# A change to a kernel

A Trainium2 kernel in Tile. Each change is traced through the code before it is run; then its result is given, and at the end why.

## The inputs

From the reference program:

~~~python
D_MODEL = 2048
BATCH = 1
SEQ = 256
DEPTH = 2
N_MIXERS = 2
NORM_EPS = 1e-6
SSD_EXPAND = 2
SSD_D_INNER = SSD_EXPAND * D_MODEL
SSD_HEAD_DIM = 64
SSD_N_HEADS = SSD_D_INNER // SSD_HEAD_DIM
SSD_N_GROUPS = 8
SSD_HEADS_PER_GROUP = SSD_N_HEADS // SSD_N_GROUPS
SSD_D_STATE = 128
SSD_CONV_WIDTH = 4
SSD_CHUNK = 128
SSD_CONV_DIM = SSD_D_INNER + 2 * SSD_N_GROUPS * SSD_D_STATE
SSD_IN_DIM = SSD_D_INNER + SSD_CONV_DIM + SSD_N_HEADS
DA_N_HEADS = 16
DA_HEAD_DIM = D_MODEL // DA_N_HEADS // 2
DA_V_DIM = 2 * DA_HEAD_DIM
Q_BLOCK = 128
D_FF = -(-8 * D_MODEL // (3 * 256)) * 256
kernel_name = "hybrid_ssd_diffattn_sandwich"
_drawn_inputs = setup_inputs
def setup_inputs(seed: int = 0) -> dict:
    key = jax.random.key(seed)
    ks = jax.random.split(key, 24)
    n_ssd = (DEPTH + 1) // 2
    n_att = DEPTH // 2
    f32 = jnp.float32
    def nrm(k, shape, scale):
        return jax.random.normal(k, shape, f32) * scale
    def gain(k, shape):
        return 1.0 + 0.02 * jax.random.normal(k, shape, f32)
    dt = jnp.exp(jax.random.uniform(ks[12], (n_ssd, SSD_N_HEADS), f32)
                 * (math.log(0.1) - math.log(0.001)) + math.log(0.001))
    return {
        "x": jax.random.normal(ks[0], (BATCH, SEQ, D_MODEL), f32),
        "norm_mix_pre": gain(ks[1], (DEPTH, D_MODEL)),
        "norm_mix_post": gain(ks[2], (DEPTH, D_MODEL)),
        "norm_ffn_pre": gain(ks[3], (DEPTH, D_MODEL)),
        "norm_ffn_post": gain(ks[4], (DEPTH, D_MODEL)),
        "ffn_w_gate": nrm(ks[5], (DEPTH, D_MODEL, D_FF), D_MODEL ** -0.5),
        "ffn_w_up": nrm(ks[6], (DEPTH, D_MODEL, D_FF), D_MODEL ** -0.5),
        "ffn_w_down": nrm(ks[7], (DEPTH, D_FF, D_MODEL), D_FF ** -0.5),
        "ssd_w_in": nrm(ks[8], (n_ssd, D_MODEL, SSD_IN_DIM), D_MODEL ** -0.5),
        "ssd_conv_w": nrm(ks[9], (n_ssd, SSD_CONV_WIDTH, SSD_CONV_DIM), SSD_CONV_WIDTH ** -0.5),
        "ssd_conv_b": nrm(ks[10], (n_ssd, SSD_CONV_DIM), 0.02),
        "ssd_dt_bias": dt + jnp.log(-jnp.expm1(-dt)),
        "ssd_a_log": jnp.log(jax.random.uniform(ks[11], (n_ssd, SSD_N_HEADS), f32, 1.0, 16.0)),
        "ssd_d": gain(ks[13], (n_ssd, SSD_N_HEADS)),
        "ssd_norm": gain(ks[14], (n_ssd, SSD_D_INNER)),
        "ssd_w_out": nrm(ks[15], (n_ssd, SSD_D_INNER, D_MODEL), SSD_D_INNER ** -0.5),
        "da_w_qkv": nrm(ks[16], (n_att, D_MODEL, 3 * D_MODEL), D_MODEL ** -0.5),
        "da_lambda_q1": nrm(ks[17], (n_att, DA_HEAD_DIM), 0.1),
        "da_lambda_k1": nrm(ks[18], (n_att, DA_HEAD_DIM), 0.1),
        "da_lambda_q2": nrm(ks[19], (n_att, DA_HEAD_DIM), 0.1),
        "da_lambda_k2": nrm(ks[20], (n_att, DA_HEAD_DIM), 0.1),
        "da_subln": gain(ks[21], (n_att, DA_V_DIM)),
        "da_w_out": nrm(ks[22], (n_att, D_MODEL, D_MODEL), D_MODEL ** -0.5),
    }
def setup_inputs(seed=0):
    import zlib
    import numpy as np
    out = dict(_drawn_inputs(seed))
    spreads = {}
    factors = {'norm_ffn_post': 3.293,
     'ssd_d': 10.078,
     'da_lambda_k1': 11.421,
     'da_lambda_q2': 4.13,
     'da_lambda_k2': 6.134,
     'da_subln': 40.672}
    for name, (base, spread) in spreads.items():
        noise = np.random.default_rng([zlib.crc32(name.encode()), seed]).standard_normal(out[name].shape)
        drawn = base * np.exp(spread * noise) if base else spread * noise
        out[name] = __import__('jax').numpy.asarray(drawn.astype(out[name].dtype))
    for name, factor in factors.items():
        out[name] = (out[name] * factor).astype(out[name].dtype)
    return out
~~~

## The kernel

This version passes the check below.

~~~python
import math
from collections import deque
from contextlib import ExitStack
import concourse.bass as bass
import concourse.tile as tile
from concourse import mybir
from concourse._compat import with_exitstack
from concourse.masks import make_causal_mask, make_identity, make_upper_triangular
F32 = mybir.dt.float32
F32R = mybir.dt.float32r
AF = mybir.ActivationFunctionType
ALU = mybir.AluOpType
AX = mybir.AxisListType
P = 128
S = 256
NT = 2
D = 2048
KD = D // P
DI = 4096
NH = 64
FF = 5632
NFC = FF // 512
EPS = 1e-6
LAMBDA_INIT = 0.8 - 0.6 * math.exp(-0.3)
NEG = -1e30
WARM = 15
LAG = 4
LAG2 = 2
SEVEN = (2, 4, 6)
PARTS = [((10, 0, 1), (20, 0, 21, 1, 2, 3), {0: (21,), 2: (21, 2)}),
         ((2, 3, 4, 5), (4, 5, 8, 6, 9, 7, 10, 11), {0: (6, 7), 2: (6, 7)}),
         ((6, 7, 8, 9), (12, 13, 16, 14, 17, 15, 18, 19), {0: (14, 15)})]
@with_exitstack
def trunk_kernel(ctx, tc, x_rows, x_cols, vec_cols, vec64, post_rows, lam_rows,
                 w_zxbc, w_dt, w_so, w_qkv, w_ao,
                 w_g0, w_u0, w_d0, w_g1, w_u1, w_d1, out):
    nc = tc.nc
    PSUM = bass.MemoryType.PSUM
    const = ctx.enter_context(tc.tile_pool(name="const", bufs=1))
    small = ctx.enter_context(tc.tile_pool(name="small", bufs=2))
    gapp = ctx.enter_context(tc.tile_pool(name="gapp", bufs=1))
    gap1 = gapp.tile([P, 40], F32, name="gap1")
    nc.gpsimd.memset(gap1, 0.0)
    mpool = ctx.enter_context(tc.tile_pool(name="mpool", bufs=2))
    actp = ctx.enter_context(tc.tile_pool(name="actp", bufs=8))
    rawp = ctx.enter_context(tc.tile_pool(name="rawp", bufs=3))
    ssd_ctx = ExitStack()
    hlA = ssd_ctx.enter_context(tc.tile_pool(name="hlA", bufs=4))
    accp = ctx.enter_context(tc.tile_pool(name="accp", bufs=4, space=PSUM))
    auxp = ctx.enter_context(tc.tile_pool(name="auxp", bufs=4, space=PSUM))
    dramp = ctx.enter_context(tc.tile_pool(name="dramp", bufs=1, space=bass.MemoryType.DRAM))
    def aux(name):
        return auxp.tile([P, 512], F32, tag="aux", name=name)
    ident = const.tile([P, P], F32, name="ident")
    make_identity(nc, ident)
    cols = const.tile([P, vec_cols.shape[1]], F32, name="cols")
    nc.scalar.dma_start(cols, vec_cols)
    o = 0
    def take(n):
        nonlocal o
        o += n
        return cols[:, o - n:o]
    pre_cols = [take(KD) for _ in range(4)]
    ssd_norm = take(DI // P)
    subln = take(1)
    dsk = take(DI // P)
    conv_b = take(48)
    conv_w = take(48 * 4).rearrange("p (c k) -> p c k", k=4)
    mhalf = const.tile([P, 1], F32, name="mhalf")
    nc.vector.memset(mhalf, -0.5)
    table = const.tile([P, 1], F32, name="table")
    nc.scalar.activation(table, mhalf, AF.Exp)
    def rstd_of(ss, n, name, eps=EPS):
        w = ss.shape[1]
        ms = small.tile([P, w], F32, tag=f"ms{w}", name=f"ms_{name}", bufs=4)
        nc.vector.tensor_scalar(ms, ss, 1.0 / n, eps, op0=ALU.mult, op1=ALU.add)
        r = small.tile([P, w], F32, tag=f"rs{w}", name=f"rs_{name}", bufs=6)
        e = mhalf if w == 1 else mhalf.to_broadcast([P, w])
        nc.gpsimd.tensor_tensor(r, ms, e, op=ALU.pow)
        return r
    gap0 = const.tile([P, 88], F32, name="gap0")
    nc.gpsimd.memset(gap0, 0.0)
    xT = [const.tile([P, 4, 2, S], F32R, name=f"xT{n}") for n in range(4)]
    xT_hi, xT_lo = [x[:, :, 0] for x in xT], [x[:, :, 1] for x in xT]
    def x_stat(kt, t):
        sl = slice(t * P, (t + 1) * P)
        return xT_hi[kt // 4][:, kt % 4, sl], xT_lo[kt // 4][:, kt % 4, sl]
    hl = [hlA, 2]
    seq = [0]
    pending = deque()
    deep = [False, 0]
    def raw_tile():
        deep[1] += 1
        if deep[0] and deep[1] % 5 in (1, 3):
            return mpool.tile([P, 4, 512], F32, tag="m", name="rawm")
        return rawp.tile([P, 4, 512], F32, tag="raw", name="raw")
    def load(src):
        raw = rawp.tile([P, 4, 512], F32, tag="raw", name="raw")
        nc.sync.dma_start(raw, src)
        return raw
    def prep(raw, scale=None):
        i = seq[0]
        seq[0] += 1
        w = raw.shape[1]
        hi = hl[0].tile([P, w, 512], F32R, tag="hi", name=f"hi{i}")
        lo = hl[0].tile([P, w, 512], F32R, tag="lo", name=f"lo{i}")
        if scale is None:
            nc.scalar.copy(hi, raw)
            nc.vector.tensor_tensor(lo, raw, hi.bitcast(F32), op=ALU.subtract)
        else:
            for j in range(w):
                nc.scalar.activation(hi[:, j], raw[:, j], AF.Copy, scale=scale[j])
                nc.vector.scalar_tensor_tensor(lo[:, j], raw[:, j], scale[j], hi[:, j].bitcast(F32),
                                               op0=ALU.mult, op1=ALU.subtract)
        return hi, lo
    def halves(src, scale=None, raw=None):
        raw = load(src) if raw is None else raw
        w = hl[1]
        for e in range(0, 4, w):
            hi, lo = prep(raw[:, e:e + w], scale and scale[e:e + w])
            for k in range(0, w, 2):
                yield hi[:, k:k + 2], lo[:, k:k + 2]
    deferred = []
    step_no = [0]
    def later(k, fn):
        at = step_no[0] + k
        i = len(deferred)
        while i and deferred[i - 1][0] > at:
            i -= 1
        deferred.insert(i, (at, fn))
    def tick():
        step_no[0] += 1
        while deferred and deferred[0][0] <= step_no[0]:
            deferred.pop(0)[1]()
    def lookup(dct, key):
        while key not in dct:
            deferred.pop(0)[1]()
        return dct[key]
    def flush(keep=0):
        while len(pending) > keep:
            pending.popleft()()
    def mv(blocks, stat, evac, lag, scale=None, loaded=()):
        acc = {}
        last = 2 * len(blocks) - 1
        def run(i, t, hi, lo):
            if i == 0:
                acc[t] = accp.tile([P, 512], F32, tag="acc", name="acc")
            for j in range(2):
                xh, xl = stat(i, j, t)
                for q, (a, b) in enumerate(((xh, hi), (xh, lo), (xl, hi))):
                    nc.tensor.matmul(acc[t], a, b[:, j], start=(i == 0 and j == 0 and q == 0),
                                     stop=(i == last and j == 1 and q == 2))
            if i == last:
                evac(t, acc[t])
        for b, src in enumerate(blocks):
            raw = loaded[b] if b < len(loaded) else None
            sc = scale(2 * b) + scale(2 * b + 1) if scale else None
            for i, (hi, lo) in enumerate(halves(src, sc, raw), 2 * b):
                run(i, 0, hi, lo)
                pending.append(lambda i=i, hi=hi, lo=lo: run(i, 1, hi, lo))
                flush(lag)
                tick()
    def ws(blocks, evac):
        flush()
        acc = [accp.tile([P, 512], F32, tag="acc", name="acc") for _ in range(4)]
        last = 2 * len(blocks) - 1
        for i, (hi, lo) in enumerate(h for src in blocks for h in halves(src)):
            for ct in range(4):
                cs = slice(ct * P, (ct + 1) * P)
                for j in range(2):
                    kt = i * 2 + j
                    x = xT[kt // 4][:, kt % 4]
                    nc.tensor.matmul(acc[ct], hi[:, j, cs], x.rearrange("p a s -> p (a s)"),
                                     start=(i == 0 and j == 0), stop=False)
                    nc.tensor.matmul(acc[ct][:, :S], lo[:, j, cs], x[:, 0], start=False,
                                     stop=(i == last and j == 1))
                if i == last:
                    evac(ct, acc[ct][:, :S], acc[ct][:, S:])
            tick()
    def pair(blocks, stat, seven, form, done):
        flush()
        acc = {}
        end = len(blocks) - 1
        def mm(k, st, hi, lo, last):
            first = k not in acc
            if first:
                acc[k] = (auxp.tile([P, 512], F32, tag="aux", name="cp") if isinstance(k, str) else
                          accp.tile([P, 512], F32, tag="acc", name="acc"))
            for q, (a, b) in enumerate(((st[0], hi), (st[0], lo), (st[1], hi))):
                nc.tensor.matmul(acc[k], a, b, start=first and q == 0, stop=last and q == 2)
        ss = {}
        for kp, src in enumerate(blocks):
            raw = raw_tile()
            for c in range(2):
                nc.sync.dma_start(raw[:, 2 * c:2 * c + 2], src[c])
            if kp in seven:
                nc.gpsimd.dma_start(raw[:, 0:1], src[0][:, 1:2], accum_op=ALU.add)
            if kp not in seven:
                hi, lo = prep(raw)
                for t in range(NT):
                    for c, e in ((0, 2), (1, 0)):
                        for j in range(2):
                            mm((t, c), stat(kp, j, t), hi[:, e + j], lo[:, e + j], kp == end and j == 1)
                        if kp == end:
                            done(t, c, acc[(t, c)], ss)
                    tick()
                continue
            last = kp == seven[-1]
            hi, lo = prep(raw[:, 1:4])
            nc.vector.tensor_tensor(raw[:, 2], raw[:, 2], raw[:, 0], op=ALU.add)
            nc.vector.tensor_tensor(raw[:, 3], raw[:, 3], raw[:, 2], op=ALU.add)
            nc.vector.tensor_tensor(raw[:, 1], raw[:, 2], raw[:, 1], op=ALU.subtract)
            sh, sl = prep(raw)
            mm("p1", stat(kp, 0, 0), hi[:, 1], lo[:, 1], last)
            mm((0, 0), stat(kp, 1, 0), hi[:, 2], lo[:, 2], False)
            mm((0, 1), form(kp, 3), hi[:, 0], lo[:, 0], False)
            tick()
            mm("p6", form(kp, 2), sh[:, 2], sl[:, 2], last)
            mm("p5", form(kp, 0), sh[:, 1], sl[:, 1], last)
            mm("p7", form(kp, 1), sh[:, 0], sl[:, 0], last)
            mm((1, 0), stat(kp, 1, 1), sh[:, 3], sl[:, 3], False)
            tick()
            if last:
                s1, u, w, x = (t512(n) for n in ("s1", "su", "sw", "sx"))
                nc.scalar.copy(s1, acc["p1"])
                nc.vector.tensor_tensor(u, acc["p6"], s1, op=ALU.subtract)
                nc.vector.tensor_tensor(w, acc["p5"], u, op=ALU.add)
                nc.vector.tensor_tensor(u, acc["p7"], u, op=ALU.add)
                nc.vector.tensor_tensor(x, acc["p7"], w, op=ALU.add)
                ss.update({(0, 0): (s1, ALU.add), (0, 1): (w, ALU.add), (1, 0): (u, ALU.subtract), (1, 1): (x, ALU.add)})
    def split(dst_hi, dst_lo, src):
        nc.scalar.copy(dst_hi, src)
        nc.vector.tensor_tensor(dst_lo, src, dst_hi.bitcast(F32), op=ALU.subtract)
    def act_piece(src, name, scale=None):
        pt = aux(f"pt_{name}").rearrange("p (a b) -> p a b", a=4)
        for j in range(4):
            nc.tensor.transpose(pt[:, j], src[:, j * P:(j + 1) * P], ident)
        hi = actp.tile([P, 4, P], F32R, tag="acth", name=f"ah_{name}")
        lo = actp.tile([P, 4, P], F32R, tag="actl", name=f"al_{name}")
        if scale is None:
            split(hi, lo, pt)
        else:
            nc.scalar.activation(hi, pt, AF.Copy, scale=scale)
            nc.vector.scalar_tensor_tensor(lo, pt, scale, hi.bitcast(F32), op0=ALU.mult, op1=ALU.subtract)
        return hi, lo
    def row_sumsq(dst, src, junk):
        nc.scalar.activation(junk, src, AF.Square, accum_out=dst)
    def make_rstd_bc(dst, rs, diag):
        dgs = [diag() for _ in range(NT)]
        for t in range(NT):
            nc.gpsimd.tensor_scalar(dgs[t], ident, rs[t], None, op0=ALU.mult)
        def spread():
            pb = aux("pb")
            for t in range(NT):
                nc.tensor.matmul(pb[:, t * P:(t + 1) * P], ones, dgs[t], start=True, stop=True)
            nc.vector.tensor_copy(dst, pb[:, :S])
        return spread
    ones = const.tile([P, P], F32, name="ones")
    nc.gpsimd.memset(ones, 1.0)
    rstd_bc = const.tile([P, S], F32, name="rstd_bc")
    s4 = ssd_ctx.enter_context(tc.tile_pool(name="s4", bufs=5))
    s2 = ssd_ctx.enter_context(tc.tile_pool(name="s2", bufs=8))
    s1 = ssd_ctx.enter_context(tc.tile_pool(name="s1", bufs=2))
    pw_ = aux("pwarm")
    for _ in range(WARM):
        nc.tensor.matmul(pw_[:, :P], ones, ones, start=True, stop=True)
    z0_raw, xcs = [], []
    for k2 in range(KD // 2):
        if k2 % 4 == 0:
            xc4 = mpool.tile([P, 4, 2, S], F32, tag="m", name="xc")
        xcs.append(xc4[:, k2 % 4])
        nc.sync.dma_start(xcs[k2], x_cols[:, 2 * k2:2 * k2 + 2])
        if k2 < 6:
            if k2 % 2 == 0:
                z0_raw.append(rawp.tile([P, 4, 512], F32, tag="raw", name="raw"))
            ks = slice(k2 % 2 * 2, k2 % 2 * 2 + 2)
            nc.sync.dma_start(z0_raw[-1][:, ks], w_zxbc[0, k2 // 2][:, ks])
    x_made = set()
    def x_first(kt):
        if kt in x_made:
            return
        x_made.add(kt)
        xc = xcs[kt // 2][:, kt % 2]
        sc = pre_cols[0][:, kt:kt + 1]
        h = xT_hi[kt // 4][:, kt % 4]
        nc.scalar.activation(h, xc, AF.Copy, scale=sc)
        nc.vector.scalar_tensor_tensor(xT_lo[kt // 4][:, kt % 4], xc, sc, h.bitcast(F32),
                                       op0=ALU.mult, op1=ALU.subtract)
    def x_first_stat(i, j, t):
        x_first(2 * i + j)
        return x_stat(2 * i + j, t)
    dts = {}
    def dt_load():
        dts["raw"] = rawp.tile([P, KD, NH], F32, tag="raw", name="dtraw")
        nc.sync.dma_start(dts["raw"], w_dt)
    def dt_split():
        dts["hi"] = hlA.tile([P, KD, NH], F32R, tag="hi", name="dthi")
        dts["lo"] = hlA.tile([P, KD, NH], F32R, tag="lo", name="dtlo")
        split(dts["hi"], dts["lo"], dts["raw"])
    def dt_product():
        pdt = dts["p"] = accp.tile([P, 512], F32, tag="acc", name="pdt")
        for kt in range(KD):
            xh, xl = xT_hi[kt // 4][:, kt % 4], xT_lo[kt // 4][:, kt % 4]
            for q, (w, xx) in enumerate(((dts["hi"], xh), (dts["hi"], xl), (dts["lo"], xh))):
                nc.tensor.matmul(pdt[:NH, :S], w[:, kt], xx, start=(kt == 0 and q == 0),
                                 stop=(kt == KD - 1 and q == 2))
    rs0, rh0 = [], []
    def row_stats(t):
        rows4 = mpool.tile([P, 4, 512], F32, tag="m", name="rows")
        nc.sync.dma_start(rows4, x_rows[t].rearrange("p (a k) -> p a k", a=4))
        rows = rows4.rearrange("p a k -> p (a k)")
        ss = small.tile([P, 1], F32, tag="ss1", name="ssin", bufs=3)
        row_sumsq(ss, rows, rows)
        rs0.append(rstd_of(ss, D, f"in{t}"))
        r = const.tile([P, 1], F32, name=f"rh0_{t}")
        nc.vector.tensor_scalar(r, rs0[t], 0.5, None, op0=ALU.mult)
        rh0.append(r)
    cwh = s1.tile([P, 48, 4], F32, tag="cwh", name="cwh", bufs=1)
    cbh = s1.tile([P, 48], F32, tag="cbh", name="cbh", bufs=1)
    def halve():
        nc.vector.tensor_scalar(cwh, conv_w, 0.5, None, op0=ALU.mult)
        nc.vector.tensor_scalar(cbh, conv_b, 0.5, None, op0=ALU.mult)
    tri = s1.tile([P, P], F32, tag="tri", name="tri", bufs=1)
    make_upper_triangular(nc, tri, 1.0, diag=True)
    v64 = s1.tile([NH, 2], F32, tag="v64", name="v64", bufs=1)
    nc.scalar.dma_start(v64, vec64)
    def ht(tag, name):
        return s1.tile([NH, S], F32, tag=tag, name=name, bufs=1)
    dt_tok = s1.tile([P, 2, NH], F32, tag="dt_tok", name="dt_tok", bufs=1)
    ac_tok = s1.tile([P, 2, NH], F32, tag="ac_tok", name="ac_tok", bufs=1)
    ex_tok = s1.tile([P, 2, NH], F32, tag="ex_tok", name="ex_tok", bufs=1)
    acum_d = dramp.tile([NH, S], F32, name="acum_d")
    dtr, ta, tb, tcx = ht("dtr", "dtr"), ht("ta", "ta"), ht("tb", "tb"), ht("tc", "tcx")
    def dt_chain():
        nc.vector.tensor_tensor(dtr, dts["p"][:NH, :S], rstd_bc[:NH], op=ALU.mult)
        nc.vector.tensor_scalar(dtr, dtr, v64[:, 0:1], None, op0=ALU.add)
        nc.vector.scalar_tensor_tensor(ta, dtr, -1.0, dtr, op0=ALU.mult, op1=ALU.max)
        nc.scalar.activation(ta, ta, AF.Exp, scale=-1.0)
        nc.vector.tensor_scalar(tb, ta, 2.0, None, op0=ALU.add)
        nc.vector.reciprocal(tb, tb)
        nc.vector.tensor_tensor(ta, ta, tb, op=ALU.mult)
        nc.vector.tensor_tensor(tb, ta, ta, op=ALU.mult)
        nc.vector.tensor_scalar(tcx, tb, 1.0 / 17, 1.0 / 15, op0=ALU.mult, op1=ALU.add)
        for k in (13, 11, 9, 7, 5, 3, 1):
            nc.vector.tensor_tensor(tcx, tcx, tb, op=ALU.mult)
            nc.vector.tensor_scalar(tcx, tcx, 1.0 / k, None, op0=ALU.add)
        nc.vector.tensor_tensor(tcx, tcx, ta, op=ALU.mult)
        nc.vector.tensor_scalar(dtr, dtr, 0.0, None, op0=ALU.max)
        nc.vector.scalar_tensor_tensor(dtr, tcx, 2.0, dtr, op0=ALU.mult, op1=ALU.add)
        aexp = s1.tile([NH, 1], F32, tag="aexp", name="aexp", bufs=1)
        nc.scalar.activation(aexp, v64[:, 1:2], AF.Exp)
        nc.vector.tensor_scalar(ta, dtr, aexp, -1.0, op0=ALU.mult, op1=ALU.mult)
        onesh = s1.tile([NH, P], F32, tag="onesh", name="onesh", bufs=1)
        nc.gpsimd.memset(onesh, 1.0)
        for c in range(2):
            cs = slice(c * P, (c + 1) * P)
            nc.vector.tensor_tensor_scan(tb[:, cs], onesh, ta[:, cs], 0.0, op0=ALU.mult, op1=ALU.add)
        nc.scalar.activation(tcx[:, :P], tb[:, :P], AF.Exp, scale=-1.0, bias=tb[:, P - 1:P])
        nc.scalar.activation(tcx[:, P:], tb[:, P:], AF.Exp)
        nc.sync.dma_start(acum_d, tb)
    def dt_token():
        pq = aux("pdt_tok")
        for k, (src, dst) in enumerate(((dtr, dt_tok), (tb, ac_tok), (tcx, ex_tok))):
            for c in range(2):
                sl = slice((k * 2 + c) * NH, (k * 2 + c + 1) * NH)
                nc.tensor.transpose(pq[:, sl], src[:, c * P:(c + 1) * P], ident[:NH, :NH])
        for k, dst in enumerate((dt_tok, ac_tok, ex_tok)):
            nc.vector.tensor_copy(dst, pq[:, k * 2 * NH:(k + 1) * 2 * NH].rearrange("p (c h) -> p c h", c=2))
    def conv_silu(ps, ch, dst):
        v = s1.tile([P, S], F32, tag="v", name="v", bufs=2)
        nc.scalar.activation(v, ps, AF.Identity, scale=cwh[:, ch, 3:4], bias=cbh[:, ch:ch + 1])
        for k in range(3):
            nc.vector.scalar_tensor_tensor(v[:, 3 - k:], ps[:, :S - 3 + k], cwh[:, ch, k:k + 1], v[:, 3 - k:],
                                           op0=ALU.mult, op1=ALU.add)
        th = s1.tile([P, S], F32, tag="th", name="th", bufs=2)
        nc.scalar.activation(th, v, AF.Tanh)
        nc.vector.scalar_tensor_tensor(dst, th, 1.0, v, op0=ALU.add, op1=ALU.mult)
    def conv_chunk(blocks, ch0, dst, then=None):
        tk = {}
        def conv():
            for e in range(2):
                pc = aux("pc").rearrange("p (a s) -> p a s", a=2)
                for a in range(2):
                    cs = slice((2 * e + a) * P, (2 * e + a + 1) * P)
                    for t in range(NT):
                        nc.tensor.transpose(pc[:, a, t * P:(t + 1) * P], tk[t][:, cs], ident)
                for a in range(2):
                    conv_silu(pc[:, a], ch0 + 2 * e + a, dst(2 * e + a))
        def evac(t, ps):
            tk[t] = s1.tile([P, 512], F32, tag="tk", name="tk")
            nc.scalar.activation(tk[t], ps, AF.Copy, scale=rs0[t])
            if t == NT - 1:
                later(1, conv)
                if then:
                    then()
        mv(blocks, lambda i, j, t: x_stat(2 * i + j, t), evac, 1)
    bT, cT = {}, {}
    def bc_chunk(which, half):
        def dst(ct):
            g = half * 4 + ct
            d = (bT, cT)[which][g] = s1.tile([P, S], F32, tag="bc", name="bc", bufs=8)
            return d
        conv_chunk([w_zxbc[16 + 2 * which + half, k] for k in range(4)], 32 + 8 * which + 4 * half, dst)
    ssd_act = {}
    def decay_load(g, c):
        mt = s4.tile([P, 8, P], F32, tag="s4", name="mt")
        nc.sync.dma_start(mt, acum_d[g * 8:g * 8 + 8, c * P:(c + 1) * P].partition_broadcast(P))
        return mt
    def decay_cb(g, c, mt):
        cs = slice(c * P, (c + 1) * P)
        for h in range(8):
            nc.scalar.activation(mt[:, h], mt[:, h], AF.Relu, scale=-1.0,
                                 bias=ac_tok[:, c, g * 8 + h:g * 8 + h + 1])
        nc.scalar.activation(mt, mt, AF.Exp, scale=-1.0)
        pcb = aux("pcb")
        nc.tensor.matmul(pcb[:, :P], bT[g][:, cs], cT[g][:, cs], start=True, stop=True)
        cbm = s1.tile([P, P], F32, tag="cbm", name="cbm")
        nc.vector.tensor_tensor(cbm, pcb[:, :P], tri, op=ALU.mult)
        nc.gpsimd.tensor_tensor(mt, mt, cbm.unsqueeze(1).to_broadcast([P, 8, P]), op=ALU.mult)
    zs, ys = {}, {}
    def z_chunk(g, stat=lambda i, j, t: x_stat(2 * i + j, t), loaded=()):
        def z_evac(t, ps):
            z = zs[(t, g)] = s2.tile([P, 512], F32, tag="zs", name="zs", bufs=2)
            th = s2.tile([P, 512], F32, tag="t2", name="zth")
            nc.scalar.activation(th, ps, AF.Tanh, scale=rh0[t])
            nc.vector.scalar_tensor_tensor(z, th, 1.0, ps, op0=ALU.add, op1=ALU.mult)
            gate_group(g, t)
        mv([w_zxbc[g, k] for k in range(4)], stat, z_evac, 1, loaded=loaded)
    def x_chunk(g):
        st, mts = {}, {}
        def dst(ct):
            if ct == 0:
                st["x"] = s4.tile([P, 4, S], F32, tag="s4", name="xg")
            return st["x"][:, ct]
        later(4, lambda: mts.update({c: decay_load(g, c) for c in range(2)}))
        for c in range(2):
            later(6 + c, lambda c=c: decay_cb(g, c, mts[c]))
        conv_chunk([w_zxbc[8 + g, k] for k in range(4)], g * 4, dst, lambda: scan_group(g, st, mts))
    def scan_group(g, st, mts):
        h8 = slice(g * 8, g * 8 + 8)
        xd = {}
        def tokens(c):
            xg = st["x"]
            px = aux("px")
            for j in range(4):
                nc.tensor.transpose(px[:, j * P:(j + 1) * P], xg[:, j, c * P:(c + 1) * P], ident)
            px3 = px.rearrange("p (h d) -> p h d", h=8)
            xdt = xd[c] = s2.tile([P, 8, 64], F32, tag="t2", name="xdt")
            nc.vector.tensor_tensor(xdt, px3, dt_tok[:, c, h8].unsqueeze(2).to_broadcast([P, 8, 64]), op=ALU.mult)
        def exb(c):
            return ex_tok[:, c, h8].unsqueeze(2).to_broadcast([P, 8, 64])
        def diag(c):
            py = st[("py", c)] = aux("py").rearrange("p (a l) -> p a l", a=4)
            for a in range(4):
                for e in range(2):
                    nc.tensor.matmul(py[e * 64:(e + 1) * 64, a], xd[c][:, 2 * a + e], mts[c][:, 2 * a + e],
                                     start=True, stop=True)
        def skip(c):
            xg, py = st["x"], st[("py", c)]
            yT = st[("yT", c)] = s2.tile([P, 4, P], F32, tag="t2", name="yT")
            for a in range(4):
                nc.vector.scalar_tensor_tensor(yT[:, a], xg[:, a, c * P:(c + 1) * P], dsk[:, g * 4 + a:g * 4 + a + 1],
                                               py[:, a], op0=ALU.mult, op1=ALU.add)
        def turn(c):
            pt = aux("pyt")
            for a in range(4):
                nc.tensor.transpose(pt[:, a * P:(a + 1) * P], st[("yT", c)][:, a], ident)
            y = s2.tile([P, 8, 64], F32, tag="t2", name="y")
            pt3 = pt.rearrange("p (h d) -> p h d", h=8)
            if c == 0:
                nc.scalar.copy(y, pt3)
            else:
                nc.vector.tensor_tensor(y, st["o"], pt3, op=ALU.add)
            ys[(c, g)] = y
            gate_group(g, c)
        def to_state():
            pbt = aux("pbt")
            nc.tensor.transpose(pbt[:, :P], bT[g][:, :P], ident)
            btok = st["b"] = s1.tile([P, P], F32, tag="btok", name="btok", bufs=1)
            nc.scalar.copy(btok, pbt[:, :P])
            nc.gpsimd.tensor_tensor(xd[0], xd[0], exb(0), op=ALU.mult)
        def new_state():
            pst = aux("pst")
            nc.tensor.matmul(pst, st["b"], xd[0].rearrange("p h d -> p (h d)"), start=True, stop=True)
            state = st["s"] = s2.tile([P, 512], F32, tag="t2", name="state")
            nc.scalar.copy(state, pst)
        def off():
            pyo = aux("pyo")
            nc.tensor.matmul(pyo, cT[g][:, P:], st["s"], start=True, stop=True)
            yo = st["o"] = s2.tile([P, 8, 64], F32, tag="t2", name="yo")
            nc.vector.tensor_tensor(yo, pyo.rearrange("p (h d) -> p h d", h=8), exb(1), op=ALU.mult)
        later(5, lambda: (tokens(0), tokens(1)))
        later(6, lambda: (diag(0), diag(1), skip(0), to_state()))
        later(7, lambda: (turn(0), skip(1)))
        later(9, new_state)
        later(10, off)
        later(11, lambda: turn(1))
    def gate_group(g, t):
        if (t, g) not in zs or (t, g) not in ys:
            return
        z = zs[(t, g)]
        yf = ys[(t, g)].rearrange("p h d -> p (h d)")
        nc.vector.scalar_tensor_tensor(yf, z, rh0[t], yf, op0=ALU.mult, op1=ALU.mult)
        ss = small.tile([P, 1], F32, tag="ss1", name="ssg", bufs=3)
        row_sumsq(ss, yf, z)
        rg = rstd_of(ss, 512, f"g{g}_{t}")
        later(3, lambda: nc.scalar.activation(yf, yf, AF.Copy, scale=rg))
        def piece():
            ssd_act[(t, g)] = act_piece(yf, f"s{g}_{t}")
        later(5, piece)
    m = {}
    def m_tile(t):
        mt = mpool.tile([P, 4, 512], F32, tag="m", name="m")
        for n in range(4):
            m[(t, n)] = mt[:, n]
        return mt
    xres, xr_of = {}, {}
    rstd = {}
    def norm_chain(t, ss4, last_mw, step, final, t512):
        rn = rstd_of(ss4[:, 3:4], D, f"post{step}_{t}", ss4[:, 0:1])
        for n in range(4):
            mw = last_mw if n == 3 else m[(t, n)]
            xt = xres[(t, n)]
            if final and n == 0:
                nc.scalar.activation(mw, mw, AF.Copy, scale=rn)
                nc.gpsimd.tensor_tensor(xt, xt, mw, op=ALU.add)
            else:
                nc.vector.scalar_tensor_tensor(xt, mw, rn, xt, op0=ALU.mult, op1=ALU.add)
            if final:
                nc.sync.dma_start(out[t * P:(t + 1) * P, n * 512:(n + 1) * 512], xt)
                continue
            pt = aux("ptx")
            for j in range(4):
                nc.tensor.transpose(pt[:, j * P:(j + 1) * P], xt[:, j * P:(j + 1) * P], ident)
            for j in range(4):
                sl = slice(t * P, (t + 1) * P)
                sc = pre_cols[step + 1][:, 4 * n + j:4 * n + j + 1]
                pj = pt[:, j * P:(j + 1) * P]
                nc.scalar.activation(xT_hi[n][:, j, sl], pj, AF.Copy, scale=sc)
                nc.vector.scalar_tensor_tensor(xT_lo[n][:, j, sl], pj, sc, xT_hi[n][:, j, sl].bitcast(F32),
                                               op0=ALU.mult, op1=ALU.subtract)
        def stats():
            st = small.tile([P, 4], F32, tag="ss4", name="ss_x", bufs=3)
            for n in range(4):
                row_sumsq(st[:, n:n + 1], xres[(t, n)], t512("junk"))
            s1_ = small.tile([P, 1], F32, tag="ss1", name="ssx", bufs=3)
            nc.vector.tensor_reduce(s1_, st, axis=AX.X, op=ALU.add)
            rstd[(step, t)] = rstd_of(s1_, D, f"pre{step}_{t}")
        if not final:
            later(5, stats)
    def out_proj(w, first, last, acts, kgs, step, final, lag, t512, pw, scale=None, ns=range(4), two={}, forms=None, md=None, mid=None):
        def sums(t, n):
            mt = m[(t, n)]
            row_sumsq(ss4[t][:, n:n + 1], mt, t512("junk"))
            dst = t512("mw") if n == 3 else mt
            (nc.vector if n == 3 else nc.gpsimd).tensor_tensor(dst, mt, pw(n), op=ALU.mult)
            return dst
        up = sorted(kgs)
        def stat(kg, j, t):
            hi, lo = lookup(acts, (t, kg // 2))
            return hi[:, kg % 2 * 2 + j], lo[:, kg % 2 * 2 + j]
        def up_stat(i, j, t):
            return stat(up[i], j, t)
        def row(t, e):
            if t not in ss4:
                ss4[t] = small.tile([P, 4], F32, tag="ss4", name="ss_m", bufs=3)
            if e not in summed[t]:
                summed[t].add(e)
                return sums(t, e)
        ss4 = {}
        summed = {t: set() for t in range(NT)}
        if last:
            pw(0)
            if two:
                pw(1)
        for n, seven in two.items():
            def done(t, c, ps, ss, n=n):
                y, op = ss[(t, c)]
                k = (t, n + 1 - c)
                nc.vector.tensor_tensor(y, ps, y, op=op)
                dst = None if last else md[t][:, (n + 1 - c) * 512:(n + 2 - c) * 512]
                if last:
                    nc.vector.tensor_tensor(m[k], m[k], y, op=ALU.add)
                elif first:
                    nc.sync.dma_start(dst, y)
                else:
                    nc.gpsimd.dma_start(dst, y, accum_op=ALU.add)
            pair([[w[n + e, kg // 2][:, kg % 2 * 2:kg % 2 * 2 + 2] for e in range(2)] for kg in kgs],
                 lambda i, j, t: stat(kgs[i], j, t), [kgs.index(kg) for kg in seven], lambda i, f: form_of(lookup(forms, kgs[i]), f), done)
            if last:
                for e in (0, 1):
                    later(4 + e, lambda e=n + e: [row(t, e) for t in range(NT)])
        if mid:
            mid()
        for n in ns:
            if last:
                if n == 2 and 0 not in ns:
                    later(6, lambda: pw(2))
                else:
                    pw(n)
            def evac(t, ps, n=n):
                if first:
                    if n == 0:
                        m_tile(t)
                    nc.scalar.copy(m[(t, n)], ps)
                else:
                    nc.vector.tensor_tensor(m[(t, n)], m[(t, n)], ps, op=ALU.add)
                if not last:
                    return
                for e in range(n):
                    row(t, e)
                dst = row(t, n)
                if n == 2:
                    p3 = small.tile([P, 1], F32, tag="ss1", name="p3", bufs=3)
                    nc.vector.tensor_reduce(p3, ss4[t][:, 0:3], axis=AX.X, op=ALU.add)
                    nc.vector.tensor_scalar(ss4[t][:, 0:1], p3, 1.0 / D, EPS, op0=ALU.mult, op1=ALU.add)
                if n == 3:
                    norm_chain(t, ss4[t], dst, step, final, t512)
            mv([w[n, kg // 2] for kg in up[::2]], up_stat, evac, LAG if last and n == 3 else lag,
               (lambda i: [scale[:, 2 * up[i] + j:2 * up[i] + j + 1] for j in range(2)]) if scale is not None else None)
    for half in range(2):
        if half == 0:
            later(2, dt_load)
            later(4, lambda: row_stats(0))
            later(5, lambda: (row_stats(1), dt_split()))
            later(7, halve)
            later(8, dt_product)
            later(8, lambda: later(1, make_rstd_bc(rstd_bc, rs0, lambda: s1.tile([P, P], F32, tag="dg", name="dg"))))
            later(10, dt_chain)
            later(15, dt_token)
            z_chunk(0, x_first_stat, z0_raw)
        bc_chunk(0, half)
        bc_chunk(1, half)
        for g in range(half * 4, half * 4 + 4, 2):
            x_chunk(g)
            x_chunk(g + 1)
            if g > 0:
                z_chunk(g)
            z_chunk(g + 1)
        if half == 0:
            out_proj(w_so, True, False, ssd_act, list(range(8)), 0, False, 1, None, None, ssd_norm)
    out_proj(w_so, False, False, ssd_act, list(range(8, 16)), 0, False, 1, None, None, ssd_norm, ns=range(0, 1))
    flush()
    ssd_ctx.close()
    postp = ctx.enter_context(tc.tile_pool(name="postp", bufs=1))
    t5 = ctx.enter_context(tc.tile_pool(name="t5", bufs=8))
    hlB = ctx.enter_context(tc.tile_pool(name="hlB", bufs=4))
    def t512(name, shape=(P, 512)):
        return t5.tile(list(shape), F32, tag="t512", name=name)
    def load_post(ix):
        def get(n):
            if n not in w:
                w[n] = t512("wpost") if n % 2 else postp.tile([P, 512], F32, tag="post", name="wpost")
                nc.sync.dma_start(w[n], post_rows[ix, n * 512:(n + 1) * 512].partition_broadcast(P))
            return w[n]
        w = {}
        return get
    def xr_tile(name, shape=(P, 2, 512), dtype=F32):
        return postp.tile(list(shape), dtype, tag="xr", name=name, bufs=4)
    def make_form(dct, key, stat, t512, keep=None):
        xf = t512("xf", (P, NT, 2, P))
        f = t512("f", (P, 4, P))
        for t in range(NT):
            for j in range(2):
                hi, lo = stat(key, j, t)
                nc.vector.tensor_tensor(xf[:, t, j], hi.bitcast(F32), lo.bitcast(F32), op=ALU.add)
        nc.vector.tensor_tensor(f[:, 0], xf[:, 1, 0], xf[:, 1, 1], op=ALU.subtract)
        nc.vector.tensor_tensor(f[:, 1], xf[:, 1, 0], xf[:, 0, 0], op=ALU.subtract)
        nc.vector.tensor_tensor(f[:, 2], xf[:, 0, 0], f[:, 0], op=ALU.subtract)
        nc.vector.tensor_tensor(f[:, 3], xf[:, 0, 1], f[:, 2], op=ALU.subtract)
        ff = dct[key] = xr_tile("ff", (P, 4, 2, P), F32R)
        split(ff[:, :, 0], ff[:, :, 1], f)
        if keep:
            nc.sync.dma_start(keep, ff.rearrange("p f h q -> p (f h q)").bitcast(F32))
    def form_of(ff, f):
        return ff[:, f, 0], ff[:, f, 1]
    def fetch_x(src):
        for t in range(NT):
            for h in range(2):
                xt = xr_tile("x")
                nc.sync.dma_start(xt, src(t, h))
                xr_of[(t, h)] = xt
                for e in range(2):
                    xres[(t, 2 * h + e)] = xt[:, e]
    fetch_x(lambda t, h: x_rows[t, :, h * 1024:(h + 1) * 1024].rearrange("p (e k) -> p e k", e=2))
    hl[:] = [hlB, 4]
    out_proj(w_so, False, True, ssd_act, list(range(8, 16)), 0, False, LAG2, t512, load_post(0), ssd_norm, ns=range(1, 4))
    def u_stat(i, j, t):
        return x_stat(2 * i + j, t)
    xr_d = [[dramp.tile([P, 1024], F32, name=f"xr_d{t}{h}") for h in range(2)] for t in range(NT)]
    def ffn(wg, wu, wd, step, final):
        acts, gt, forms, keep, dforms = {}, {}, {}, {}, {}
        def rs(t):
            return lookup(rstd, (step - 1, t))
        def g_evac(t, ps):
            gt[(t, 10)] = t512("g")
            nc.scalar.activation(gt[(t, 10)], ps, AF.Silu, scale=rs(t))
        def u_evac(t, ps):
            g = gt[(t, 10)]
            nc.vector.scalar_tensor_tensor(g, ps, rs(t), g, op0=ALU.mult, op1=ALU.mult)
            acts[(t, 10)] = act_piece(g, f"f{step}_10_{t}")
        def kp_stat(kp, j, t):
            return x_stat(2 * kp + j, t)
        def kg_stat(kg, j, t):
            hi, lo = lookup(acts, (t, kg // 2))
            return hi[:, kg % 2 * 2 + j], lo[:, kg % 2 * 2 + j]
        def form(kp, f):
            return form_of(lookup(forms, kp), f)
        def g_done(p):
            def done(t, c, ps, ss):
                g, op = ss[(t, c)]
                gt[(t, 2 * p + 1 - c)] = g
                nc.vector.tensor_tensor(g, ps, g, op=op)
                nc.scalar.activation(g, g, AF.Silu, scale=rs(t))
            return done
        def u_done(p):
            def done(t, c, ps, ss):
                ch = 2 * p + 1 - c
                g = gt[(t, ch)]
                y, op = ss[(t, c)]
                nc.vector.tensor_tensor(y, ps, y, op=op)
                nc.vector.scalar_tensor_tensor(g, y, rs(t), g, op0=ALU.mult, op1=ALU.mult)
                def piece():
                    acts[(t, ch)] = act_piece(g, f"f{step}_{ch}_{t}")
                later(3, piece)
            return done
        def twos(w, c):
            return [[w[c + e, kp // 2, :, kp % 2 * 2:kp % 2 * 2 + 2] for e in range(2)] for kp in range(8)]
        mv([wg[10, k] for k in range(4)], u_stat, g_evac, LAG)
        for t in range(NT):
            rs(t)
            for h in range(2):
                nc.sync.dma_start(xr_d[t][h].rearrange("p (e k) -> p e k", e=2), xr_of[(t, h)])
        for k, kp in enumerate(SEVEN):
            keep[kp] = dramp.tile([P, 8 * P], F32, name=f"form{step}_{kp}")
            later(1 + 3 * k, lambda kp=kp: make_form(forms, kp, kp_stat, t512, keep[kp]))
        mv([wu[10, k] for k in range(4)], u_stat, u_evac, LAG2)
        def form_later(k, kg):
            later(k, lambda: make_form(dforms, kg, kg_stat, t512))
        md = [dramp.tile([P, D], F32, name=f"md{step}_{t}") for t in range(NT)]
        deep[0] = True
        for pi, (part, kgs, two) in enumerate(PARTS):
            if pi:
                for kp in SEVEN:
                    forms[kp] = xr_tile("ff", (P, 4, 2, P), F32R)
                    nc.gpsimd.dma_start(forms[kp].rearrange("p f h q -> p (f h q)"), keep[kp])
            for c in part:
                if c < 10 and c % 2 == 0:
                    if c == part[-2]:
                        form_later(6, two[0][0])
                    pair(twos(wg, c), kp_stat, SEVEN, form, g_done(c // 2))
                    if c == part[-2] and len(two[0]) > 1:
                        form_later(6, two[0][1])
                    pair(twos(wu, c), kp_stat, SEVEN, form, u_done(c // 2))
            if pi == 0:
                form_later(8, two[2][1])
            if pi < len(PARTS) - 1:
                out_proj(wd, pi == 0, False, acts, kgs, step, final, LAG2, t512, None, ns=(), two=two, forms=dforms,
                         md=md)
            else:
                deep[0] = False
                later(4, lambda: [nc.sync.dma_start(m_tile(t).rearrange("p n c -> p (n c)"), md[t])
                                  for t in range(NT)])
                out_proj(wd, False, True, acts, kgs, step, final, LAG2, t512, load_post(step), ns=range(2, 4),
                         two=two, forms=dforms,
                         mid=lambda: fetch_x(lambda t, h: xr_d[t][h].rearrange("p (e k) -> p e k", e=2)))
    ffn(w_g0, w_u0, w_d0, 1, False)
    causal = t512("causal", (P, P))
    make_causal_mask(nc, causal, NEG)
    lamv = t512("lamv", (P, 4, 64))
    nc.scalar.dma_start(lamv, lam_rows.partition_broadcast(P))
    lsum = const.tile([P, 2], F32, name="lsum")
    for e in range(2):
        nc.vector.tensor_tensor(lamv[:, 2 * e], lamv[:, 2 * e], lamv[:, 2 * e + 1], op=ALU.mult)
        nc.vector.tensor_reduce(lsum[:, e:e + 1], lamv[:, 2 * e], axis=AX.X, op=ALU.add)
    nc.scalar.activation(lsum, lsum, AF.Exp)
    neglam = const.tile([P, 1], F32, name="neglam")
    nc.vector.tensor_tensor(neglam, lsum[:, 1:2], lsum[:, 0:1], op=ALU.subtract)
    nc.vector.tensor_scalar(neglam, neglam, -LAMBDA_INIT, None, op0=ALU.add)
    subc = const.tile([P, 1], F32, name="subc")
    nc.vector.tensor_scalar(subc, subln, 1.0 - LAMBDA_INIT, None, op0=ALU.mult)
    att = {}
    qsc = []
    def attention_group(hg):
        v = {}
        def v_evac(t, ps):
            if t == 0:
                vt = mpool.tile([P, 4, 512], F32, tag="m", name="v")
                v.update({e: vt[:, e] for e in range(NT)})
            nc.scalar.activation(v[t], ps, AF.Copy, scale=lookup(rstd, (1, t)))
        mv([w_qkv[8 + hg, k] for k in range(4)], u_stat, v_evac, LAG2 if hg else LAG)
        flush()
        if hg == 0:
            make_rstd_bc(rstd_bc, [lookup(rstd, (1, t)) for t in range(NT)], lambda: t512("dg", (P, P)))()
            for t in range(NT):
                qsc.append(const.tile([P, 1], F32, name=f"qsc{t}"))
                nc.vector.tensor_scalar(qsc[t], rstd[(1, t)], 0.125, None, op0=ALU.mult)
        qk = {}
        def qk_evac(which, ct, ps, pl):
            if ct % 2 == 0:
                qk[(which, ct // 2)] = actp.tile([P, 2, S], F32, tag=("acth", "actl")[which], name="qk")
            dst = qk[(which, ct // 2)][:, ct % 2]
            nc.scalar.copy(dst, pl)
            nc.vector.tensor_tensor(dst, dst, ps, op=ALU.add)
            if which:
                nc.vector.tensor_tensor(dst, dst, rstd_bc, op=ALU.mult)
        for which in range(2):
            ws([w_qkv[4 * which + hg, k] for k in range(4)],
               lambda ct, ps, pl, which=which: qk_evac(which, ct, ps, pl))
        prT, es, sms = {}, {}, {}
        def softmax(t, hps):
            nk, ts, nh = t + 1, slice(t * P, (t + 1) * P), 2 * len(hps)
            sc = [aux(f"sc{c}")[:, :nh * nk * P].rearrange("p (h k) -> p h k", h=nh) for c in range(2)]
            for h in range(nh):
                qT, kT = qk[(0, hps[h // 2])], qk[(1, hps[h // 2])]
                for c in range(2):
                    cp = slice(c * 64, (c + 1) * 64)
                    nc.tensor.matmul(sc[c][:, h], qT[cp, h % 2, ts], kT[cp, h % 2, :nk * P], start=True, stop=True)
            mx = small.tile([P, 2, 4], F32, tag="mx", name="mx", bufs=4)[:, :, :nh]
            sm = small.tile([P, 2, 4], F32, tag="sm", name="sm", bufs=4)[:, :, :nh]
            e = []
            for c in range(2):
                nc.vector.tensor_tensor(sc[c][:, :, ts], sc[c][:, :, ts],
                                        causal.unsqueeze(1).to_broadcast([P, nh, P]), op=ALU.add)
                nc.vector.tensor_reduce(mx[:, c], sc[c], axis=AX.X, op=ALU.max)
                nc.vector.tensor_scalar(mx[:, c], mx[:, c], qsc[t], -1.0, op0=ALU.mult, op1=ALU.mult)
                e.append(t512("e", (P, nh, nk * P)))
                for h in range(nh):
                    nc.scalar.activation(e[c][:, h], sc[c][:, h], AF.Exp, scale=qsc[t], bias=mx[:, c, h:h + 1],
                                         accum_out=sm[:, c, h:h + 1])
            nc.vector.reciprocal(sm, sm)
            for h in range(nh):
                nc.vector.tensor_scalar(e[1][:, h], e[1][:, h], sm[:, 1, h:h + 1], neglam,
                                        op0=ALU.mult, op1=ALU.mult)
                nc.vector.scalar_tensor_tensor(e[0][:, h], e[0][:, h], sm[:, 0, h:h + 1], e[1][:, h],
                                               op0=ALU.mult, op1=ALU.add)
            for i, hp in enumerate(hps):
                es[(t, hp)] = e[0][:, 2 * i:2 * i + 2]
        def turn(t, hp):
            nk, e = t + 1, es[(t, hp)]
            pp = aux("pp")[:, :2 * nk * P].rearrange("p (h b q) -> p h b q", h=2, b=nk)
            for h in range(2):
                for kb in range(nk):
                    nc.tensor.transpose(pp[:, h, kb], e[:, h, kb * P:(kb + 1) * P], ident)
            prT[(t, hp)] = t512("prT", (P, 2, nk, P))
            nc.scalar.copy(prT[(t, hp)], pp)
        def weigh(t):
            po = aux("po")
            for hh in range(4):
                hs = slice(hh * P, (hh + 1) * P)
                for kb in range(t + 1):
                    nc.tensor.matmul(po[:, hs], prT[(t, hh // 2)][:, hh % 2, kb], v[kb][:, hs],
                                     start=kb == 0, stop=kb == t)
            po3 = po.rearrange("p (h d) -> p h d", h=4)
            ob = t512("ob", (P, 4, P))
            nc.scalar.activation(ob, po3, AF.Square)
            ss = small.tile([P, 4], F32, tag="sso", name="sso", bufs=2)
            nc.vector.tensor_reduce(ss, ob, axis=AX.X, op=ALU.add)
            ro = rstd_of(ss, P, f"o{hg}_{t}")
            nc.vector.tensor_tensor(ob, po3, ro.unsqueeze(2).to_broadcast([P, 4, P]), op=ALU.mult)
            es[t] = ob
        def piece(t):
            att[(t, hg)] = act_piece(es[t].rearrange("p h d -> p (h d)"), f"o{hg}_{t}", scale=subc)
        softmax(0, (0, 1))
        later(2, lambda: (turn(0, 0), softmax(1, (0,))))
        later(3, lambda: (turn(0, 1), softmax(1, (1,))))
        later(4, lambda: (weigh(0), turn(1, 0)))
        later(5, lambda: turn(1, 1))
        later(7, lambda: weigh(1))
        later(8, lambda: piece(0))
        later(10, lambda: piece(1))
    for hg in range(4):
        attention_group(hg)
    out_proj(w_ao, True, True, att, list(range(8)), 2, False, LAG2, t512, load_post(2))
    ffn(w_g1, w_u1, w_d1, 3, True)
    flush()
def _pack(w):
    k, n = w.shape
    return w.reshape(k // 512, 4, P, n // 512, 512).transpose(3, 0, 2, 1, 4)
def _cols(v):
    v = v.reshape(v.shape[0] // P, P, -1).transpose(1, 0, 2)
    return v.reshape(P, -1)
def _layout(np, a):
    x = a["x"][0]
    w_in = a["ssd_w_in"][0]
    n_zxbc = 2 * DI + 2048
    return {
        "x_rows": x.reshape(NT, P, D),
        "x_cols": x.T.reshape(KD, P, S).transpose(1, 0, 2),
        "vec_cols": np.concatenate(
            [_cols(a["norm_mix_pre"][0]), _cols(a["norm_ffn_pre"][0]), _cols(a["norm_mix_pre"][1]),
             _cols(a["norm_ffn_pre"][1]), _cols(a["ssd_norm"][0]), _cols(a["da_subln"][0]),
             _cols(np.repeat(a["ssd_d"][0], DI // NH)),
             _cols(a["ssd_conv_b"][0]), _cols(a["ssd_conv_w"][0].T)], axis=1),
        "vec64": np.stack([a["ssd_dt_bias"][0], a["ssd_a_log"][0]], axis=1),
        "post_rows": np.stack([a["norm_mix_post"][0], a["norm_ffn_post"][0],
                               a["norm_mix_post"][1], a["norm_ffn_post"][1]]),
        "lam_rows": np.stack([a["da_lambda_q1"][0], a["da_lambda_k1"][0],
                              a["da_lambda_q2"][0], a["da_lambda_k2"][0]]),
        "w_zxbc": _pack(w_in[:, :n_zxbc]),
        "w_dt": w_in[:, n_zxbc:].reshape(KD, P, NH).transpose(1, 0, 2),
        "w_so": _pack(a["ssd_w_out"][0]),
        "w_qkv": _pack(a["da_w_qkv"][0]),
        "w_ao": _pack(a["da_w_out"][0]),
        "w_g0": _pack(a["ffn_w_gate"][0]), "w_u0": _pack(a["ffn_w_up"][0]), "w_d0": _pack(a["ffn_w_down"][0]),
        "w_g1": _pack(a["ffn_w_gate"][1]), "w_u1": _pack(a["ffn_w_up"][1]), "w_d1": _pack(a["ffn_w_down"][1]),
    }
def kernel(**inputs):
    import numpy as _np
    import concourse.bacc as _bacc
    import concourse.tile as _tile
    from concourse import mybir as _mybir
    from concourse.bass_utils import run_bass_kernel_spmd as _run
    nc = _bacc.Bacc("TRN2", target_bir_lowering=False, num_devices=1)
    arrays, args = {}, []
    for name, v in _layout(_np, {k: _np.asarray(v) for k, v in inputs.items()}).items():
        v = _np.ascontiguousarray(v)
        arrays[f"in_{name}_dram"] = v
        args.append(nc.dram_tensor(f"in_{name}_dram", v.shape, _mybir.dt.from_np(v.dtype), kind="ExternalInput").ap())
    args.append(nc.dram_tensor("out_0_dram", (S, D), _mybir.dt.float32, kind="ExternalOutput").ap())
    with _tile.TileContext(nc) as tc:
        trunk_kernel(tc, *args)
    r = _run(nc, [arrays], core_ids=[0])
    return r.results[0]["out_0_dram"].reshape(1, S, D)
~~~

## The check

Each version is built for the chip and then run in the instruction-level simulator with its race detector on. The run must end, and the outputs must be finite and agree with the reference within bounds. A version can fail by a data race, a semaphore race, a deadlock, NaN or inf, wrong values, a read of memory that it has not written, or a refusal by the build. The simulator fills memory that was never written with NaN and refuses most reads of bytes that still belong to an earlier tile. Tile gives a tile its slot at its first write; tiles of one tag take their slots in the order in which the code first writes them, while other ready work may be reordered; a deadlock over slots is found when the kernel is built.

## Change 1, to the kernel above

~~~diff
--- before.py
+++ after.py
@@ -27,6 +27,8 @@
 LAG = 4
 LAG2 = 2
 SEVEN = (2, 4, 6)
+SEVEN_G = (2, 3, 4, 6)
+SEVEN_F = (3, 2, 4, 6)
 PARTS = [((10, 0, 1), (20, 0, 21, 1, 2, 3), {0: (21,), 2: (21, 2)}),
          ((2, 3, 4, 5), (4, 5, 8, 6, 9, 7, 10, 11), {0: (6, 7), 2: (6, 7)}),
          ((6, 7, 8, 9), (12, 13, 16, 14, 17, 15, 18, 19), {0: (14, 15)})]
@@ -731,7 +733,7 @@
             rs(t)
             for h in range(2):
                 nc.sync.dma_start(xr_d[t][h].rearrange("p (e k) -> p e k", e=2), xr_of[(t, h)])
-        for k, kp in enumerate(SEVEN):
+        for k, kp in enumerate(SEVEN_F):
             keep[kp] = dramp.tile([P, 8 * P], F32, name=f"form{step}_{kp}")
             later(1 + 3 * k, lambda kp=kp: make_form(forms, kp, kp_stat, t512, keep[kp]))
         mv([wu[10, k] for k in range(4)], u_stat, u_evac, LAG2)
@@ -741,14 +743,20 @@
         deep[0] = True
         for pi, (part, kgs, two) in enumerate(PARTS):
             if pi:
-                for kp in SEVEN:
+                def reload(kp):
                     forms[kp] = xr_tile("ff", (P, 4, 2, P), F32R)
                     nc.gpsimd.dma_start(forms[kp].rearrange("p f h q -> p (f h q)"), keep[kp])
+                forms.clear()
+                for k, kp in zip((0, 0, 1, 5), SEVEN_F):
+                    if k:
+                        later(k, lambda kp=kp: reload(kp))
+                    else:
+                        reload(kp)
             for c in part:
                 if c < 10 and c % 2 == 0:
                     if c == part[-2]:
-                        form_later(6, two[0][0])
-                    pair(twos(wg, c), kp_stat, SEVEN, form, g_done(c // 2))
+                        form_later(8, two[0][0])
+                    pair(twos(wg, c), kp_stat, SEVEN_G if pi else SEVEN, form, g_done(c // 2))
                     if c == part[-2] and len(two[0]) > 1:
                         form_later(6, two[0][1])
                     pair(twos(wu, c), kp_stat, SEVEN, form, u_done(c // 2))
~~~

### Trace

1. The diff, hunk by hunk.
   - Constants: `SEVEN_G = (2, 3, 4, 6)` and `SEVEN_F = (3, 2, 4, 6)` are added.
   - Form building: four forms are built per `ffn`, at `later` offsets 1, 4, 7, 10, instead of three. Touches tag `xr` (4 slots), tag `t512`, and DRAM tiles `form{step}_3`.
   - Reload for `pi` > 0: `forms.clear()`, then kp 3 and 2 reloaded at once, kp 4 at tick 1, kp 6 at tick 5. Touches `xr` and the gpsimd DMA queue.
   - Part loop: the first `dforms` entry moves from tick 6 to tick 8, and the gate product uses four seven-product blocks when `pi` > 0. Touches `raw`, `hi`/`lo`, `aux`, `acc`.

2. First build. Does a fourth form find an `xr` slot? The four `x` tiles hold all four slots. The lines `rs(t)` and then `nc.sync.dma_start(xr_d[t][h]..., xr_of[(t, h)])` come first; once `rs(t)` returns, `stats`, the last other reader of `xres`, has been run. After those stores every `x` tile can be released, so forms 3, 2, 4, 6 take the four slots in that order.

3. Ticks of that build. `mv` over four blocks with `hl[1]` = 4 gives two halves per block, so 8 ticks. Forms 3, 2, 4 come at ticks 1, 4, 7. Form 6 (offset 10) falls on tick 2 of the `wg` pair for c = 0, in block 0, and is first read in block 6. Its `xf` and `f` take two `t512` slots; the two `gt[(t, 10)]` tiles are finished by `act_piece` after the `flush()`. Eight slots suffice.

4. Who reads form 3 when `pi` = 0? Both pairs use `SEVEN`, so nothing does. Its accessors are `split` and the store to `keep[3]`, and it is released after that DMA. `dforms[21]` is requested at tick 8 of the c = 0 gate pair (`part[-2]` of `(10, 0, 1)` is 0) and can take that slot. Live: 2, 4, 6 and dform 21, four. `dforms[2]` comes at tick 8 of the first `out_proj` pair, after the up pair's matmuls on forms 2, 4, 6 are all issued. No excess here.

5. Reload at `pi` = 1. Sequence on the tag: dform 21, dform 2, then reloads 3, 2, 4, 6. All `out_proj` matmuls on dforms 21 and 2 precede the reloads in code, so each new tile waits only on earlier instructions. In rotation, 3 and 2 land on the old forms 4 and 6, and 4 and 6 on dforms 21 and 2. The gpsimd queue may stall on a release, but the matmuls awaited read weights whose accumulate DMAs were queued earlier. No cycle forms.

6. Stale handles: could `form` find an old `forms[4]` before its reload? `forms.clear()` empties the same dict that `form` closes over, and `lookup` pops deferred work until the key appears. Trips in the c = 2 gate pair: block 2 (before tick 5) reads kp 2, present; block 3 reads kp 3, present; block 4 reads kp 4, reloaded at tick 1; block 6 reads kp 6, reloaded at tick 5. Each lambda binds `kp=kp`. `keep[3]` is written in full by the first build's store of `ff`, shape P by 1024, and the reload reads the same shape. The float32r destination from a float32 source counts as a cast, which the Trainium skill's DMA page allows from GpSimd; the reload stays on `nc.gpsimd`.

7. The tight point: forms 3, 2, 4, 6 fill all slots, then dform 6 is requested in the c = 4 gate pair. Does form 3 still have a reader to come? Every block makes two ticks: blocks 0 to 3 end at 2, 4, 6, 8. Block 3 is seven-product, and its lines read `form(kp, 3)`, `form(kp, 2)`, `form(kp, 0)`, `form(kp, 1)` before its second `tick()`. Tick 8 therefore fires after form 3's last matmul; the up pairs use `SEVEN` and never read it. Early popping is excluded because all four keys are present and `rs(t)` is already stored.

8. dform 7 comes at tick 6 of the c = 4 up pair. Block 2 there ends at tick 6, after form 2's last read. Live: 4, 6, dform 6, dform 7. `kg_stat` for 6 and 7 needs `acts[(t, 3)]`, made by pieces of the c = 2 up pair at ticks 1 and 2 of the next pair. With `pi` = 2 the same holds for 14 and 15 with ch 7, at c = 8. The `mid` `fetch_x` wants four slots after the last seven-product pair is issued, so no later reader holds one.

9. PSUM in a pair with four sevens. Names p1, p5, p6, p7 take the four `aux` slots from block 2 to block 6, as with three sevens, because both tuples begin at 2 and end at 6. Pieces needing `aux` run at ticks 1 and 2, before block 2, and the new callbacks use no PSUM. The `acc` tiles start in block 0 and stop in block 7, which is in neither tuple.

10. Values. `last = kp == seven[-1]` is kp 6 for both tuples, so p1, p5, p6, p7 are summed over 2, 3, 4, 6 and combined once. Does block 3 get operands of its own? `stat(3, j, t)` reads kt 6 and 7, `make_form(forms, 3, kp_stat, ...)` the same, and the weights are `w[c + e, 1, :, 2:4]`. The accumulating DMA adds row 1 of the same `src[0]` into `raw[:, 0:1]`. The combination is linear in blocks, so adding block 3 to the set leaves the sum exact apart from rounding, still with hi/lo splits.

11. `raw`, `hi` and `lo`. Three consecutive seven blocks allocate two `hi` and two `lo` each, so up to six of each pass through four slots. `hi` is read only by `prep` and the `mm` calls of its own block, so at most two of each must coexist. The in-place sums on `raw` come after the first `prep` in code and are tracked by access. The count of `raw_tile()` calls is unchanged. SBUF pools do not grow; DRAM gains one 512 KiB tile per `ffn`.

12. Weighing. No fault was found. The riskiest access is dform 6 (and dform 14) taking form 3's slot with all four occupied; it is closed by the second `tick()` of block 3 coming after that block's four form reads, with the delay raised to 8. The forecast is that the build finds no slot cycle and the outputs agree; the remaining doubt is scheduler order and rounding.

Verdict before the run: it passes the check (chance of passing: 91 in 100).

### Result

The version passed the check.

## Why change 1 passed

A near version deadlocked:

~~~text
DeadlockException: Deadlock detected!
Tile wpost_11151 (needed by I-11152, InstDMACopy from kernel.py::655) is waiting for a slot of tag 'post' of pool 'postp' (bufs=1); all of that tag's slots are held by wpost_10722.
Tile pt_f1_3_1_8306 (needed by I-8307, InstMatmult from kernel.py::238) is waiting for a slot of tag 'aux' of pool 'auxp' (bufs=4); all of that tag's slots are held by cp_8260, cp_8290, cp_8294, cp_8298.
Tile acc_8594 (needed by I-8595, InstMatmult from kernel.py::191) is waiting for a slot of tag 'acc' (without tag= or offset=, a tile's tag is its name) of pool 'accp' (bufs=4); all of that tag's slots are held by acc_8264, acc_8268, acc_8302, acc_8349.
[cut]
~~~

From that version to this one:

~~~diff
--- before.py
+++ after.py
@@ -28,5 +28,6 @@
 LAG2 = 2
 SEVEN = (2, 4, 6)
-SEVEN_G = (0, 2, 4, 6)
+SEVEN_G = (2, 3, 4, 6)
+SEVEN_F = (3, 2, 4, 6)
 PARTS = [((10, 0, 1), (20, 0, 21, 1, 2, 3), {0: (21,), 2: (21, 2)}),
          ((2, 3, 4, 5), (4, 5, 8, 6, 9, 7, 10, 11), {0: (6, 7), 2: (6, 7)}),
@@ -733,5 +734,5 @@
             for h in range(2):
                 nc.sync.dma_start(xr_d[t][h].rearrange("p (e k) -> p e k", e=2), xr_of[(t, h)])
-        for k, kp in enumerate(SEVEN_G):
+        for k, kp in enumerate(SEVEN_F):
             keep[kp] = dramp.tile([P, 8 * P], F32, name=f"form{step}_{kp}")
             later(1 + 3 * k, lambda kp=kp: make_form(forms, kp, kp_stat, t512, keep[kp]))
@@ -747,5 +748,5 @@
                     nc.gpsimd.dma_start(forms[kp].rearrange("p f h q -> p (f h q)"), keep[kp])
                 forms.clear()
-                for k, kp in zip((0, 0, 1, 5), SEVEN_G):
+                for k, kp in zip((0, 0, 1, 5), SEVEN_F):
                     if k:
                         later(k, lambda kp=kp: reload(kp))
@@ -755,5 +756,5 @@
                 if c < 10 and c % 2 == 0:
                     if c == part[-2]:
-                        form_later(6, two[0][0])
+                        form_later(8, two[0][0])
                     pair(twos(wg, c), kp_stat, SEVEN_G if pi else SEVEN, form, g_done(c // 2))
                     if c == part[-2] and len(two[0]) > 1:
~~~

The place most easily broken is `aux`, four slots. A seven-product block takes `p1`, `p6`, `p5`, `p7` and holds them until `if last:` at block 6. The previous up pair's `later(3, piece)` calls fire at ticks 1 and 2 of the next pair, and `act_piece` needs `aux` too. `SEVEN_G = (2, 3, 4, 6)` starts after tick 4, so the pieces are first.

The near version's `(0, 2, 4, 6)` takes all four slots in block 0, before tick 2. The message shows this: `pt_f1_3_1_8306` waits on four `cp` tiles. The holders cannot finish first, likely because `form_later(6, two[0][0])` builds form kg 6 from chunk 3's pieces. Its `f` is the `t512` tile first written before `s1`, `su`, `sw`, `sx`, which release the `cp` tiles; `f` needs the waiting piece. That closes the cycle; `acc_8594` and `wpost_11151` queue behind it.

The rule, first writes of a tag in code order, is the checker's; the counts come from the code. The block added to `SEVEN` is then block 3 instead of block 0. Form 3's slot is then handed over at `form_later(8, ...)`, after that block's last form read.

The trace in hindsight. Step 9 decided it: "Pieces needing `aux` run at ticks 1 and 2, before block 2", the block where the first seven-product block now starts; in the near version tick 2 comes after block 0 has taken all four slots. Steps 7 and 8 add the `xr` slot count, which recounts correctly: block 3 ends at tick 8, block 2 at tick 6. Step 5's "In rotation" guesses at the allocator's choice of slot, but its argument does not need it. The trace did not follow the `t512` order between a form's `f` and `s1`; step 9 makes it harmless. The result settles the doubts of step 12 on scheduler order and rounding, in the simulator only; on the chip, not run.

To carry over. When a change moves an accumulation that holds every PSUM slot of a tag to an earlier block, count the ticks at which deferred work of the previous phase still needs that tag, and check whether the release waits on that work through another tag's first-write order.
